# Rework of the column layout, load and store pieces, and multiply schedule of a hand-synchronised GELU(x·y) kernel, with one multiply moved to GpSimd

A Trainium2 kernel in Tile, reviewed for correctness before it was run.

## The reference

~~~python
import numpy as np
def setup_inputs():
    batch, dim = 1024, 4096
    return {
        "x": np.random.randn(batch, dim).astype(np.float32),
        "y": np.random.randn(batch, dim).astype(np.float32),
    }
def reference(x: np.ndarray, y: np.ndarray) -> np.ndarray:
    z = x * y
    return (0.5 * z * (1 + np.tanh(np.sqrt(2 / np.pi) * (z + 0.044715 * z ** 3)))).astype(np.float32)
import numpy as _np_drawn
_drawn = setup_inputs
def setup_inputs():
    _np_drawn.random.seed(50398192)
    return _drawn()
~~~

## The kernel before

This version passed the check below.

~~~python
from contextlib import ExitStack
import concourse.bass as bass
import concourse.tile as tile
from concourse import bass_utils, mybir
from concourse._compat import with_exitstack
F32 = mybir.dt.float32
GELU = mybir.ActivationFunctionType.Gelu_apprx_tanh
PIECES = [(0, 1280), (1280, 17664), (17664, 32768)]
Y_LOADS = [(1280, 17664, 4056), (17664, 32768, 0), (0, 1280, 15104)]
Y_FREE = [0, 3, 4]
STEPS = [[4096] * 4, [2048] * 7 + [768], [1280]]
STORES = [(1280, 17664), (17664, 32768), (0, 1280)]
Y_BUF = 20440
def _hoist(nc, issued):
    here = nc.cur_bb.bb.instructions
    first = nc.main_func.blocks[0].instructions
    for ins in issued:
        del here[next(k for k, i in enumerate(here) if i is ins or i.name == ins.name)]
    engine = issued[0].engine
    at = next(
        k
        for k, i in enumerate(first)
        if i.engine == engine and type(i).__name__ == "InstDrain"
    )
    first[at:at] = issued
@with_exitstack
def kernel_body(
    ctx: ExitStack,
    tc: tile.TileContext,
    x: bass.AP,
    y: bass.AP,
    out: bass.AP,
):
    nc = tc.nc
    P = nc.NUM_PARTITIONS
    def columns(t, a, b):
        flat = t.flatten_outer_dims().rearrange("r c -> (r c)")
        pa, pb = next(q for q in PIECES if q[0] <= a and b <= q[1])
        return flat[P * pa : P * pb].rearrange("(p c) -> p c", p=P)[:, a - pa : b - pa]
    tc.close()
    tc.compile()
    xs = nc.alloc_sbuf_tensor("xs", [P, PIECES[-1][1]], F32).ap()
    ys = nc.alloc_sbuf_tensor("ys", [P, Y_BUF], F32).ap()
    sem_x = [nc.alloc_semaphore(f"sem_x{i}") for i in range(len(PIECES))]
    sem_y = [nc.alloc_semaphore(f"sem_y{i}") for i in range(len(Y_LOADS))]
    sem_mul = nc.alloc_semaphore("sem_mul")
    sem_act = nc.alloc_semaphore("sem_act")
    sem_o = [nc.alloc_semaphore(f"sem_o{i}") for i in range(len(STORES))]
    def load_x(i):
        a, b = PIECES[i]
        return nc.sync.dma_start(out=xs[:, a:b], in_=columns(x, a, b)).then_inc(sem_x[i], 16)
    def load_y(i):
        a, b, r = Y_LOADS[i]
        return nc.sync.dma_start(
            out=ys[:, r : r + b - a], in_=columns(y, a, b)
        ).then_inc(sem_y[i], 16)
    _hoist(nc, [load_x(0).ins, load_x(1).ins])
    load_y(0)
    load_x(2)
    for i in range(1, len(Y_LOADS)):
        if Y_FREE[i]:
            nc.sync.wait_ge(sem_mul, Y_FREE[i])
        load_y(i)
    n = 0
    done = {}
    for i, (a, b, r) in enumerate(Y_LOADS):
        for j, (xa, xb) in enumerate(PIECES):
            if xa <= a < xb:
                nc.vector.wait_ge(sem_x[j], 16)
        nc.vector.wait_ge(sem_y[i], 16)
        c = a
        for w in STEPS[i]:
            nc.vector.tensor_mul(
                out=xs[:, c : c + w],
                in0=xs[:, c : c + w],
                in1=ys[:, r + c - a : r + c - a + w],
            ).then_inc(sem_mul, 1)
            n += 1
            done[c + w] = n
            nc.scalar.wait_ge(sem_mul, n)
            nc.scalar.activation(
                out=xs[:, c : c + w], in_=xs[:, c : c + w], func=GELU
            ).then_inc(sem_act, 1)
            c += w
    for i, (a, b) in enumerate(STORES):
        if i == 0:
            nc.sync.wait_ge(sem_y[-2], 16)
        nc.sync.wait_ge(sem_act, done[b])
        nc.sync.dma_start(out=columns(out, a, b), in_=xs[:, a:b]).then_inc(sem_o[i], 16)
    for i in range(len(STORES) - 1):
        nc.sync.wait_ge(sem_o[i], 16)
    nums = sorted(s.num for s in [*sem_x, *sem_y, *sem_o[:-1], sem_mul, sem_act])
    assert nums == list(range(nums[0], nums[-1] + 1))
    nc.sync.sem_clear(range(nums[0], nums[-1] + 1))
    nc.sync.wait_ge(sem_o[-1], 16).then_inc(sem_o[-1], -16)
_INS = ['x', 'y']
_OUTS = [((1024, 4096), 'float32')]
def kernel(**inputs):
    import numpy as _np
    import concourse.bacc as _bacc
    import concourse.tile as _tile
    from concourse import mybir as _mybir
    from concourse.bass_utils import run_bass_kernel_spmd as _run
    nc = _bacc.Bacc("TRN2", target_bir_lowering=False, num_devices=1)
    arrays, args = {}, []
    for name in _INS:
        a = _np.ascontiguousarray(inputs[name])
        if a.dtype.kind in "iu":
            a = a.astype(_np.int64)
        arrays[f"in_{name}_dram"] = a
        args.append(nc.dram_tensor(f"in_{name}_dram", a.shape, _mybir.dt.from_np(a.dtype), kind="ExternalInput").ap())
    for i, (shape, dtype) in enumerate(_OUTS):
        dt = _mybir.dt.from_np(_np.dtype(dtype))
        args.append(nc.dram_tensor(f"out_{i}_dram", shape, dt, kind="ExternalOutput").ap())
    with _tile.TileContext(nc) as tc:
        kernel_body(tc, *args)
    r = _run(nc, [arrays], core_ids=[0])
    got = tuple(r.results[0][f"out_{i}_dram"] for i in range(len(_OUTS)))
    return got[0]
~~~

## The change

The kernel computes the tanh-approximate GELU of x·y on a [1024, 4096] float32 pair, now viewing every DRAM tensor as 128 partitions of 32768 contiguous columns, so loads, steps and stores may be cut at different places. The work becomes one flat list of 13 steps; one 2048-column multiply runs on GpSimd beside VectorE, and the small last y piece is taken out of order. Each engine waits once on each load it needs. ScalarE follows the step list and counts into one semaphore, and the output leaves in two large stores.

~~~diff
--- before.py
+++ after.py
@@ -4,13 +4,22 @@
 from concourse import bass_utils, mybir
 from concourse._compat import with_exitstack
 F32 = mybir.dt.float32
 GELU = mybir.ActivationFunctionType.Gelu_apprx_tanh
-PIECES = [(0, 1280), (1280, 17664), (17664, 32768)]
-Y_LOADS = [(1280, 17664, 4056), (17664, 32768, 0), (0, 1280, 15104)]
+COLUMNS = 32768
+X_LOADS = [(0, 1280), (1280, 16384), (16384, 32768)]
+Y_LOADS = [(0, 16384, 4056), (16384, 31488, 0), (31488, 32768, 15104)]
 Y_FREE = [0, 3, 4]
-STEPS = [[4096] * 4, [2048] * 7 + [768], [1280]]
-STORES = [(1280, 17664), (17664, 32768), (0, 1280)]
+STEPS = [
+    *((0, c, 4096, False) for c in range(0, 16384, 4096)),
+    (1, 16384, 1024, False),
+    (1, 17408, 2048, False),
+    (1, 19456, 2048, False),
+    (1, 21504, 2048, True),
+    (2, 31488, 1280, False),
+    *((1, c, min(2048, 31488 - c), False) for c in range(23552, 31488, 2048)),
+]
+STORES = [(0, 16384), (16384, 32768)]
 Y_BUF = 20440
 def _hoist(nc, issued):
     here = nc.cur_bb.bb.instructions
     first = nc.main_func.blocks[0].instructions
@@ -33,22 +42,21 @@
 ):
     nc = tc.nc
     P = nc.NUM_PARTITIONS
     def columns(t, a, b):
-        flat = t.flatten_outer_dims().rearrange("r c -> (r c)")
-        pa, pb = next(q for q in PIECES if q[0] <= a and b <= q[1])
-        return flat[P * pa : P * pb].rearrange("(p c) -> p c", p=P)[:, a - pa : b - pa]
+        return t.flatten_outer_dims().rearrange("(p a) c -> p (a c)", p=P)[:, a:b]
     tc.close()
     tc.compile()
-    xs = nc.alloc_sbuf_tensor("xs", [P, PIECES[-1][1]], F32).ap()
+    xs = nc.alloc_sbuf_tensor("xs", [P, COLUMNS], F32).ap()
     ys = nc.alloc_sbuf_tensor("ys", [P, Y_BUF], F32).ap()
-    sem_x = [nc.alloc_semaphore(f"sem_x{i}") for i in range(len(PIECES))]
+    sem_x = [nc.alloc_semaphore(f"sem_x{i}") for i in range(len(X_LOADS))]
     sem_y = [nc.alloc_semaphore(f"sem_y{i}") for i in range(len(Y_LOADS))]
     sem_mul = nc.alloc_semaphore("sem_mul")
+    sem_pool = nc.alloc_semaphore("sem_pool")
     sem_act = nc.alloc_semaphore("sem_act")
     sem_o = [nc.alloc_semaphore(f"sem_o{i}") for i in range(len(STORES))]
     def load_x(i):
-        a, b = PIECES[i]
+        a, b = X_LOADS[i]
         return nc.sync.dma_start(out=xs[:, a:b], in_=columns(x, a, b)).then_inc(sem_x[i], 16)
     def load_y(i):
         a, b, r = Y_LOADS[i]
         return nc.sync.dma_start(
@@ -60,37 +68,39 @@
     for i in range(1, len(Y_LOADS)):
         if Y_FREE[i]:
             nc.sync.wait_ge(sem_mul, Y_FREE[i])
         load_y(i)
-    n = 0
-    done = {}
-    for i, (a, b, r) in enumerate(Y_LOADS):
-        for j, (xa, xb) in enumerate(PIECES):
-            if xa <= a < xb:
-                nc.vector.wait_ge(sem_x[j], 16)
-        nc.vector.wait_ge(sem_y[i], 16)
-        c = a
-        for w in STEPS[i]:
-            nc.vector.tensor_mul(
-                out=xs[:, c : c + w],
-                in0=xs[:, c : c + w],
-                in1=ys[:, r + c - a : r + c - a + w],
-            ).then_inc(sem_mul, 1)
-            n += 1
-            done[c + w] = n
-            nc.scalar.wait_ge(sem_mul, n)
-            nc.scalar.activation(
-                out=xs[:, c : c + w], in_=xs[:, c : c + w], func=GELU
-            ).then_inc(sem_act, 1)
-            c += w
+    waited = {nc.vector: set(), nc.gpsimd: set()}
+    muls = {nc.vector: 0, nc.gpsimd: 0}
+    sem_of = {nc.vector: sem_mul, nc.gpsimd: sem_pool}
+    for i, c, w, on_pool in STEPS:
+        engine = nc.gpsimd if on_pool else nc.vector
+        needed = [sem_y[i]] + [
+            sem_x[j] for j, (xa, xb) in enumerate(X_LOADS) if xa < c + w and c < xb
+        ]
+        for sem in needed:
+            if sem.num not in waited[engine]:
+                waited[engine].add(sem.num)
+                engine.wait_ge(sem, 16)
+        a, b, r = Y_LOADS[i]
+        engine.tensor_mul(
+            out=xs[:, c : c + w],
+            in0=xs[:, c : c + w],
+            in1=ys[:, r + c - a : r + c - a + w],
+        ).then_inc(sem_of[engine], 1)
+        muls[engine] += 1
+        nc.scalar.wait_ge(sem_of[engine], muls[engine])
+        nc.scalar.activation(
+            out=xs[:, c : c + w], in_=xs[:, c : c + w], func=GELU
+        ).then_inc(sem_act, 1)
     for i, (a, b) in enumerate(STORES):
         if i == 0:
             nc.sync.wait_ge(sem_y[-2], 16)
-        nc.sync.wait_ge(sem_act, done[b])
+        nc.sync.wait_ge(sem_act, max(n for n, (_, c, _, _) in enumerate(STEPS, 1) if a <= c < b))
         nc.sync.dma_start(out=columns(out, a, b), in_=xs[:, a:b]).then_inc(sem_o[i], 16)
     for i in range(len(STORES) - 1):
         nc.sync.wait_ge(sem_o[i], 16)
-    nums = sorted(s.num for s in [*sem_x, *sem_y, *sem_o[:-1], sem_mul, sem_act])
+    nums = sorted(s.num for s in [*sem_x, *sem_y, *sem_o[:-1], sem_mul, sem_pool, sem_act])
     assert nums == list(range(nums[0], nums[-1] + 1))
     nc.sync.sem_clear(range(nums[0], nums[-1] + 1))
     nc.sync.wait_ge(sem_o[-1], 16).then_inc(sem_o[-1], -16)
 _INS = ['x', 'y']
~~~

## The check

The check is the build for the chip, then a run in the instruction-level simulator with its race detector on. The run must end, and the outputs must be finite and agree with the reference within bounds. The ways it can end:

A. it passes
B. a data race: two accesses to the same memory (SBUF, PSUM or DRAM) that nothing orders, a PSUM bank conflict among them
C. a semaphore race: a wait that different increments can meet, or an increment or clear that is not ordered with a wait and can change what the wait sees
D. deadlock or hang: instructions wait on each other for ever, whether the build finds the cycle, the simulator stops, or the run times out
E. NaN or inf turns up in an output or on the way
F. wrong values: finite, but they differ from the reference by more than the check allows
G. a read of memory that was never written or still holds another tile's data, or an access out of bounds
H. the build refuses the kernel: no space, an operand or instruction that the hardware rules do not allow, or a check of the builder such as low-precision accumulation
I. the chip stops the program with an error

## The review, before the run

**Layout and coverage.** `rearrange("(p a) c -> p (a c)", p=P)` gives 8 rows, 32768 contiguous elements per partition. x, y and out all use it, so elements stay matched. X_LOADS and STORES each tile 0–32768.

The steps cover 0–16384 in four pieces, then 16384, 17408, 19456 and 21504 (Pool) up to 23552. Steps at 23552, 25600, 27648 and 29696 (width 1792) reach 31488, and step 9 covers 31488–32768. There are no gaps or overlaps.

**ys reuse.** This is the tightest buffer.
- y0 fills ys[4056:20440]. Multiplies 1–4 read 4056–8152, 8152–12248, 12248–16344 and 16344–20440.
- y1 writes [0:15104], which touches only multiplies 1–3, and sync waits for `sem_mul` ≥ 3.
- y2 writes [15104:16384], which touches multiplies 3 and 4, and sync waits for 4.
- The first four steps are all on VectorE, so `sem_mul` alone is the right counter. y1 and y2 do not overlap.
- Pool reads ys[5120:7168], inside y1, and no later load overwrites it.

**Loads before multiplies.**
- Step 1 spans x0 and x1. The test `xa < c + w and c < xb` selects both, so VectorE waits on `sem_y[0]`, `sem_x[0]` and `sem_x[1]`.
- Step 5 adds `sem_y[1]` and `sem_x[2]`.
- Step 9 adds `sem_y[2]`.
- `waited` is kept per engine, so GpSimd makes its own waits on `sem_y[1]` and `sem_x[2]`. VectorE's waits are not borrowed for Pool.

**Multiply to activation.** VectorE increments `sem_mul` 12 times and Pool increments `sem_pool` once. ScalarE waits on `sem_of[engine]` at `muls[engine]`, reaching 12 and 1. Each semaphore has one producing engine, so no mixed increments can meet a wait. Pool and VectorE touch disjoint columns of xs, and both only read ys. A Pool instruction reading another core's partitions does not arise: there is one Pool multiply, fed by DMA.

**Stores.** `sem_act` is incremented only by ScalarE, in step order. Store 0 waits for 4, and the first four activations are exactly columns 0–16384. Store 1 waits for 13, the whole list. The out-of-order y2 step is covered because the wait takes the maximum step index, not the index of the last column.

**Progress.** y2 needs four VectorE multiplies, which need only y0, x0 and x1. Step 9 on VectorE waits for y2, and sync issues y2 before it waits for any activation. ScalarE waiting for Pool at step 8 does not hold VectorE. No cycle exists.

**Clears.** `nums` includes `sem_pool`, allocated between `sem_mul` and `sem_act`, so the range stays contiguous. Sync clears after `sem_act` = 13, which follows all waits by ScalarE, VectorE and Pool, and after waiting on `sem_o[0]`. Pool's waits are ordered through `sem_pool`, ScalarE and `sem_act`. `sem_o[1]` is waited on and lowered separately.

**Hardware rules.** xs takes 131072 B and ys 81760 B per partition, the same sizes as in the passing version. GpSimd touches only SBUF; the Trainium skill's GPSIMD Engine Reference describes an elementwise `tensor_tensor` there, slower but legal. All operands start at partition 0. DMA rows are at most 65536 B, a width already used. The hoist still moves only x0 and x1.

**Numerics.** The fp32 multiply and the activation function are unchanged. Every byte read has been loaded.

**Least trust.** Two places remain:
- The dicts keyed by `nc.vector` and `nc.gpsimd` need those attributes to be stable, hashable objects, and `tensor_mul` must exist on GpSimd.
- The two output stores are now interleaved in DRAM, with partition p owning [32768p, 32768p+16384) and the next 16384. They are unordered but byte-disjoint, so only a detector working on bounding ranges would object.

Chances: A 0.87, B 0.03, C 0.02, D 0.01, E 0.01, F 0.01, G 0.01, H 0.03, I 0.01.

Forecast: A

## The result

The version passed the check. It also gave the right result on a Trainium2 chip.

## Which parts matter

Each of these was run through the same check:

- the change without its part at lines 92 to 92 (from `nums = sorted(s.num for s in [*sem_x, *sem_y, *sem_o[:-1], sem_mul, se`) of the kernel before: was refused by the build ("AssertionError:  /   line 126, in kernel: kernel_body(tc, *args) /   line 103, in kernel_body: assert nums == list(range(nums[0], nums[-1] + 1))")

## Why

The refused run settles one place. The ten semaphores to clear are three `sem_x`, three `sem_y`, `sem_mul`, `sem_pool`, `sem_act` and `sem_o[0]`. `sem_pool` is allocated in the middle. Without the changed `nums` line its number is a gap, and `assert nums == list(range(nums[0], nums[-1] + 1))` stops the build, as the message shows. With it, the range is whole and stops short of `sem_o[1]`, which the last store is still counting up. The other slips named below were not run.

**Operands loaded before use.** The cuts of x and y no longer agree. Step 1 covers columns 0–4096, while x0 ends at 1280. The test `xa < c + w and c < xb` picks both x0 and x1. The old test `xa <= a < xb`, applied to the start of the step, would pick x0 only. Columns 1280–4096 would then be read with no wait on `sem_x[1]` before them.

**Waits per engine.** `waited` has one set for each engine, so GpSimd makes its own waits on `sem_y[1]` and `sem_x[2]` before step 8. One shared set would have let VectorE's waits at step 5 stand in for GpSimd's, and those do not hold GpSimd back.

**Reuse of `ys`.** The y1 load writes 0–15104 and the y2 load writes 15104–16384. Multiply 3 reads 12248–16344 and multiply 4 reads 16344–20440.
- y1 must wait for three multiplies.
- y2 must wait for four, because it overlaps the fourth by 40 columns. `Y_FREE = [0, 3, 4]` says exactly this. A 3 in the last place would leave those 40 columns unordered.
- Steps 1 to 4 all run on VectorE, so `sem_mul` counts them alone.

**Counts into ScalarE.** `sem_of[engine]` with `muls[engine]` gives each producer its own semaphore. `sem_mul` reaches 12 and `sem_pool` reaches 1. With a single semaphore, an increment from either engine could meet a wait meant for the other.

**Stores.** `sem_act` counts activations in the order of STEPS. The step that ends at column 32768 is step 9, but the second store also needs steps 10 to 13. The `max(...)` over step numbers gives 4 for the first store and 13 for the second. The old rule, `done[b]`, counted at the last column, would give 9 and let the store read four ranges whose multiplies and activations nothing orders before it.

**Progress.** In code order, sync issues the y1 and y2 loads before any wait on `sem_act`. Those loads need only multiplies 1 to 4, which need y0, x0 and x1. Step 9's wait for y2 can therefore be met.

**Clears.** The clear follows `sem_act` ≥ 13. Every activation follows its multiply, and each multiply follows its engine's load waits, so no wait on a cleared semaphore is left. `sem_o[0]` has been waited on by then.

The pass also settles three things that reading left open. The dictionaries keyed by engine work, the builder accepts `tensor_mul` on GpSimd, and the interleaved ranges of the two unordered stores are not reported as a race. The evidence does not settle which of the other lines are needed, nor whether the change makes the kernel faster.

## On a chip

The version gave the right result on a Trainium2 chip, so what a simulator pass leaves open about the values was answered there for the run shown. Speed remains open: the Trainium skill, in "SBUF — State Buffer", says that a VectorE instruction with two SBUF inputs and a GpSimd instruction that reads SBUF contend for an exclusive port lock, which can delay either multiply; the two touch disjoint columns, so the values do not depend on which goes first. No timing is shown.

## The review in hindsight

The review was right, and the deciding steps were numeric. It worked out the `ys` ranges and concluded "y2 writes [15104:16384], which touches multiplies 3 and 4", then matched that to the wait for 4. It also saw that the second store's wait is "the maximum step index, not the index of the last column", the place where the reordered y2 piece could have gone wrong.

Its remark that `sem_pool` belongs in `nums` so that "the range stays contiguous" is borne out by the refused run. The two doubts it kept, engine objects as dictionary keys and the interleaved store ranges, were closed by the pass.

One thin spot: it noted the overlap of y2 with multiply 4 without saying that it is only 40 columns, 16344–16384, which is what makes a wait for 4 rather than 3 necessary.

## What to carry to other kernels

When steps are reordered or moved to another engine, recompute each counter wait from the positions of all the steps it must cover, counted among the steps that increment that counter in the new order, not from the end of a column range. When load cuts and step cuts stop coinciding, derive the waits from range overlap, separately for each engine. When a semaphore is added to a kernel that clears a range of numbers, add it to the cleared list as well and check that its waits and increments are ordered before the clear; here the kernel's own assertion caught the omission, because the new number lay inside the range.
